# Hybrid gated linear attention and SSD block with adaLN and feed-forward

A Trainium2 kernel in Tile, and a series of changes to it. Each change is traced through the code, then its result is given.

The kernel runs a transformer-style block over 320 tokens: normalised and modulated input, four gated-linear-attention heads, eight SSD groups, a mixing projection and a feed-forward part. Every large product is taken as three float32r matmuls on high and low parts, with weights brought in by `Stream` through the "raw", "whi" and "wlo" tiles and sums kept in four "mm" PSUM tiles. The recurrent work of heads and groups is written as generators that `Background.tick` advances between the matmul blocks, and `Ada` computes the modulation table `mod` in small units beside them. TensorE instructions are kept in code order by `manual_schedule`. The other engines are ordered by tile dependencies, slot releases and the added edges of `now` and `after`.

## The inputs

The reference program's inputs, by name, type and shape:

~~~text
x_prompt: float32 [1, 256, 2048]
x_sample: float32 [8, 8, 2048]
c_prompt: float32 [1, 2048]
c_sample: float32 [8, 2048]
state_gla: float32 [1, 8, 4, 256, 512]
state_ssm: float32 [1, 8, 64, 64, 128]
state_conv: float32 [1, 8, 3, 6144]
w_ada: float32 [1, 2048, 12288]
b_ada: float32 [1, 12288]
w_in: float32 [1, 2048, 20560]
w_gla_gate: float32 [1, 16, 1024]
b_gla_gate: float32 [1, 1024]
gla_norm: float32 [1, 512]
w_gla_proj: float32 [1, 2048, 2048]
conv_w: float32 [1, 4, 6144]
conv_b: float32 [1, 6144]
dt_bias: float32 [1, 64]
A_log: float32 [1, 64]
d_skip: float32 [1, 64]
ssd_norm: float32 [1, 4096]
w_ssd_proj: float32 [1, 4096, 2048]
w_mix_out: float32 [1, 2048, 2048]
w_ffn_in: float32 [1, 2048, 11264]
w_ffn_out: float32 [1, 5632, 2048]
final_norm: float32 [2048]
~~~

## The kernel

This version passes the check below. Parts that the changes do not touch are left out, as marked.

~~~python
from contextlib import ExitStack
import numpy as np
import concourse.bass as bass
import concourse.bacc as bacc
import concourse.tile as tile
from concourse import mybir
from concourse.bass_utils import run_bass_kernel_spmd
F32 = mybir.dt.float32
F32R = mybir.dt.float32r
I32 = mybir.dt.int32
AF = mybir.ActivationFunctionType
ALU = mybir.AluOpType
PSUM = bass.MemoryType.PSUM
DRAM = bass.MemoryType.DRAM
D = 2048
NT = 320
NP = 256
NS = 64
KT = 16
EPS = 1e-6
GH = 4
NG = 8
FFC = (8, 8, 6)
ADA_ORDER = [1, 5, 2, 6, 3, 7] + list(range(8, 24))
NQ = 21
N_S = 10
N_ST = 10
N_N = 5
GATE_Q = 1
FLUSH = 2
SPARE = (8, 16)
AHEAD0 = 4
AHEAD = 4
NORM_SLOTS = (2, 5)
S_AHEAD = 2
GLA_ORDER = ("i5", "i7", "p0", "i6", "i8", "p1", "i10", "i9", "p2", "i11")
C_MASK = 0
C_SEL = 448
C_ROW = 512
C_N = 516
E_ONES = 0
E_IDENT = 128
E_BA = 256
E_N = 352
V_GN = 0
V_SN = 4
V_FN = 36
V_DS = 52
V_CB = 84
V_CW = 132
V_N = 324
def hybrid_kernel(tc, ctx, a, o):
    nc = tc.nc
    V, S, G = nc.vector, nc.scalar, nc.gpsimd
    const = ctx.enter_context(tc.tile_pool(name="const", bufs=1))
    stage = ctx.enter_context(tc.tile_pool(name="stage", bufs=2))
    pool = ctx.enter_context(tc.tile_pool(name="pool", bufs=1))
    psum = ctx.enter_context(tc.tile_pool(name="psum", bufs=1, space=PSUM))
    dram = ctx.enter_context(tc.tile_pool(name="dram", bufs=1, space=DRAM))
    ctx.enter_context(tc.manual_schedule(engines={mybir.EngineType.PE}))
    def qtile(dt=F32, name="q"):
        t = pool.tile([128, 4, NT], dt, tag="q", bufs=NQ, name=name)
        return t
    def stile(shape, dt=F32, name="s"):
        t = pool.tile(shape, dt, tag="s", bufs=N_S, name=name)
        return t
    def ntile(shape, dt=F32, name="n"):
        t = pool.tile(shape, dt, tag="n", bufs=N_N, name=name)
        return t
    def mm_ps():
        t = psum.tile([128, 512], F32, tag="mm", bufs=4, name="mm")
        return t
    def ax_ps(name="ax"):
        t = psum.tile([128, 512], F32, tag="ax", bufs=3, name=name)
        return t
    erl = const.tile([128, E_N], F32)
    cst = const.tile([128, C_N], F32)
    vec = const.tile([128, V_N], F32)
# ... lines 79 to 82 left out
    eps_t = const.tile([128, 1], F32)
    one_t = const.tile([128, 1], F32)
    mod = const.tile([128, 96, 9], F32)
    V.memset(eps_t, EPS)
    V.memset(one_t, 1.0)
    def tt(eng, out, in0, in1, op):
        return eng.tensor_tensor(out=out, in0=in0, in1=in1, op=op)
    def act(out, in_, func, **kw):
        return S.activation(out=out, in_=in_, func=func, **kw)
    class Tensor:
        last = None
        def matmul(self, *args, **kw):
            Tensor.last = nc.tensor.matmul(*args, **kw)
        def transpose(self, *args, **kw):
            Tensor.last = nc.tensor.transpose(*args, **kw)
    T = Tensor()
    def now(x):
        if Tensor.last is not None:
            after(x, Tensor.last)
        return x
    def after(x, y):
        tc.add_manual_dep(x.ins, y.ins.name, mybir.DependencyInfo(mybir.DependencyClass.NoSync, mybir.DependencyReason.DATA),
                          reason="take the buffer no earlier than its data")
    def split(hi, lo, src, eng=V):
        first = S.copy(hi, src)
        return first, tt(eng, lo, src, hi.bitcast(F32), ALU.subtract)
    class Background:
        def __init__(self):
            self.queue = []
            self.wait = 0
        def add(self, gen):
            self.queue.append(gen)
        def tick(self):
            if self.wait > 0:
                self.wait -= 1
                return
            if self.queue:
                try:
                    self.wait = next(self.queue[0]) or 0
                except StopIteration:
                    self.queue.pop(0)
        def drain(self):
            while self.queue:
                self.wait = 0
                self.tick()
    bg = Background()
    def load_raw(src, spare=False):
        if spare:
            raw = pool.tile([128, 1024], F32, tag="q", bufs=NQ, name="araw")
        else:
            raw = stage.tile([128, 1024], F32, tag="raw", bufs=4, name="raw")
        load = nc.sync.dma_start(raw, src)
        if spare:
            now(load)
        return raw
    def split_w(raw):
        whi = stage.tile([128, 1024], F32R, tag="whi", bufs=3, name="whi")
        wlo = stage.tile([128, 1024], F32R, tag="wlo", bufs=3, name="wlo")
        return (whi, wlo), split(whi, wlo, raw)
    class Stream:
        def __init__(self, plan):
            self.plan = plan
            self.raws = []
            self.parts = []
            self.used = 0
            self.hold = []
        def fetch(self, n):
            while len(self.raws) < min(self.used + n, len(self.plan)):
                name, i, q, h = self.plan[len(self.raws)]
                self.raws.append(load_raw(a[name][i, q, :, h * 1024:(h + 1) * 1024]))
        def ahead(self, n):
            self.fetch(n)
            while len(self.parts) < min(self.used + n, len(self.plan)):
                i = len(self.parts)
                part, ops = split_w(self.raws[i])
                self.parts.append(part)
                hold = self.hold.pop(0) if self.hold else None
                for x, y in zip(ops, hold or ()):
                    after(x, y)
        def take(self, name):
            assert self.plan[self.used] == name, (self.plan[self.used], name)
            self.ahead(1)
            self.used += 1
            return self.parts[self.used - 1]
    STAGES = ((0, (0,)), (0, (1,)), (1, (0, 1)), (2, (0, 1)), (3, (0, 1)))
    COLS = (1, 2, 4, 3, 0)
    def win(i):
        return [("w_in", i, q) for q in range(4)]
    def plan():
        p = []
        for w in GLA_ORDER:
            p += win(int(w[1:])) if w[0] == "i" else [("w_gp", int(w[1:]), n) for n in range(4)]
        for g in range(NG):
            base = 12 + 5 * (g // 2)
            if g % 2 == 0:
                p += win(base)
            p += win(base + 1 + 2 * (g % 2))
            p += win(base + 2 + 2 * (g % 2))
            p += [("w_gp", 3, n) for n in range(4)] if g == 0 else [("w_sp", g - 1, n) for n in range(4)]
        for c in range(4):
            p += win(32 + c)
            if c == 0:
                p += [("w_sp", NG - 1, n) for n in range(4)]
            p += win(36 + c)
        p += [("w_mix", n, q) for n in range(4) for q in range(4)]
        c0 = 0
        for nch in FFC:
            p += [("w_fi", c0 + c, q) for c in range(nch) for q in range(4)]
            p += [("w_fo", n, c0 // 2 + q) for n in range(4) for q in range(nch // 2)]
            c0 += nch
        return [("w_in", ci, q, h) for q, halves in STAGES for ci in COLS for h in halves] + [
            w + (h,) for w in p for h in range(2)]
    stream = Stream(plan())
    c_s = const.tile([128, KT, 32], F32)
    V.memset(c_s, 0.0)
    c_raw = stile([128, KT, 9], name="c_raw")
    nc.sync.dma_start(c_raw, a["cT"])
    act(c_s[:, :, 0:9], c_raw, AF.Silu)
    class Ada:
        def __init__(self):
            self.units = []
            for h in range(2):
                for c in (0, 4):
                    self.units += [(a["w_adf"][c // 4, h, u], c, 2 * h, 2, u) for u in range(2)]
            for j, c in enumerate(ADA_ORDER):
                self.units += [(a["w_ada"][j, q], c, 0, 4, q) for q in range(4)]
            self.loaded = []
            self.parts = []
            self.ps = None
            self.hold = None
        def load(self, small=False, spare=False):
            if self.units:
                src, c, b0, nb, q = self.units.pop(0)
                if small:
                    raws = []
                    for h in range(4):
                        raw = stile([128, 512], name="araw")
                        now(nc.sync.dma_start(raw, src[:, h * 512:(h + 1) * 512]))
                        raws.append(raw)
                else:
                    raws = [load_raw(src[:, h * 1024:(h + 1) * 1024], spare or c < 8) for h in range(2)]
                self.loaded.append((c, b0, nb, q, raws))
        def mm(self):
            self.flush()
            if not self.loaded:
                return
            c, b0, nb, q, raws = self.loaded.pop(0)
            if q == 0:
                t = psum.tile([128, 512], F32, tag="ad", bufs=1, name="ad")
                self.ps = t
            w = 128 * nb
            m = 2048 // w
            n = m // len(raws)
            for j in range(m):
                T.matmul(self.ps[32 * (j % 4):32 * (j % 4) + 32, :w], c_s[:, m * q + j, :],
                         raws[j // n][:, (j % n) * w:(j % n) * w + w], start=q == 0 and j < 4,
                         stop=q == nb - 1 and j >= m - 4, tile_position=(0, 32 * (j % 4)))
            if q == nb - 1:
                part = stile([128, 512], name="adap")
                S.copy(part[:, :w], self.ps[:, :w])
                self.parts.append((c, b0, nb, part))
        def flush(self):
            while self.parts:
                c, b0, nb, part = self.parts.pop(0)
                p2 = ax_ps("p2")
                for i in range(nb):
                    T.transpose(p2[:, 128 * i:128 * i + 128], part[:, i * 128:(i + 1) * 128], ident)
                blk = 4 * c + b0
                dst = mod[:, blk:blk + nb, :]
                bias = erl[:, E_BA + blk:E_BA + blk + nb].unsqueeze(2).to_broadcast([128, nb, 9])
                src = pool.tile([128, nb, 9], F32, tag="ada", bufs=1, name="strips")
                V.tensor_reduce(out=src, in_=p2[:, 0:128 * nb].rearrange("p (a j m) -> p a m j", j=4, m=32)[:, :, 0:9],
                                axis=mybir.AxisListType.X, op=ALU.add)
                if c // 4 in (1, 4):
                    x = V.scalar_tensor_tensor(out=dst, in0=src, scalar=1.0, in1=bias, op0=ALU.add, op1=ALU.add)
                else:
                    x = tt(V, dst, src, bias, ALU.add)
                if self.hold:
                    after(x, self.hold)
                    self.hold = None
                if c // 4 == 2:
                    V.tensor_scalar(out=dst, in0=dst, scalar1=0.5, scalar2=None, op0=ALU.mult)
        def busy(self):
            return bool(self.units or self.loaded)
    ada = Ada()
    def block(ps, wh, wl, xh, xl, start, stop):
        T.matmul(ps, wh, xh, start=start, stop=False)
        T.matmul(ps, wh, xl, start=False, stop=False)
        T.matmul(ps, wl, xh, start=False, stop=stop)
    def quad_mm(pss, name, xq, first, last, evac, n_ada, apart, later):
        xh, xl = xq
        if n_ada:
            ada.load()
        for h in range(2):
            wh, wl = stream.take(name + (h,))
            for mb in range(4):
                for k2 in range(2):
                    kk = 2 * h + k2
                    c = k2 * 512 + mb * 128
                    block(pss[mb][:, :NT], wh[:, c:c + 128], wl[:, c:c + 128],
                          xh[:, kk], xl[:, kk], first and kk == 0, last and kk == 3)
                if mb == 0:
                    stream.ahead(1 if apart and last and h == 1 else S_AHEAD)
                if h == 0 and mb == 1 and later is not None:
                    later()
                if last and h == 1 and evac is not None:
                    evac(mb, pss)
                bg.tick()
        if n_ada:
            ada.mm()
    quad_no = [0]
    ada_every = [0]
    def gemm(names, quads, evac, apart=False):
        pss = [mm_ps() for _ in range(4)]
        n = len(names)
        for q in range(n):
            quad_no[0] += 1
            xq = quads(q) if callable(quads) else quads[q]
            quad_mm(pss, names[q], xq, q == 0, q == n - 1, evac,
                    1 if ada_every[0] and len(ada.units) > 4 and quad_no[0] % ada_every[0] == 0 else 0, apart,
                    (lambda: quads(q + 1)) if callable(quads) and q + 1 < n else None)
    def rstd_from(accs, n):
        ps = ax_ps("sum")
        for i, acc in enumerate(accs):
            T.matmul(ps[:, :NT], ones, acc, start=i == 0, stop=i == len(accs) - 1)
        r = ntile([128, NT], name="rstd")
        act(r, ps[:, :NT], AF.Sqrt, scale=1.0 / n, bias=eps_t)
        V.reciprocal(r, r)
        return r
    TOK = ((0, 0), (128, 0), (192, 64))
    def rstd_sums(ps, accs):
        for tb, (t0, _) in enumerate(TOK):
            for i, acc in enumerate(accs):
                T.matmul(ps[:, tb:tb + 1], acc[:, t0:t0 + 128], ones[:, 0:1], start=i == 0, stop=i == len(accs) - 1)
    def rstd_rows(ps, n):
        v = const.tile([128, 3], F32, name="v")
        act(v, ps[:, 0:3], AF.Sqrt, scale=1.0 / n, bias=eps_t)
        V.reciprocal(v, v)
        for tb, (t0, skip) in enumerate(TOK):
            T.matmul(ps[:, 64 + t0 + skip:192 + t0], v[:, tb:tb + 1].to_broadcast([128, 128]), ident[:, skip:],
                     start=True, stop=True)
        return ps[:, 64:64 + NT]
    def sqrt_table(x):
        after(S.preload_act_table_set("sqrt_and_others"), x)
    def sq_acc(acc, src, first, eng):
        if first:
            act(acc, src, AF.Square)
        else:
            s = ntile([128, NT], name="sq")
            act(s, src, AF.Square)
            tt(eng, acc, acc, s, ALU.add)
    def bc_seq(blk):
        return mod[:, blk, 1:9].unsqueeze(2).to_broadcast([128, 8, 8])
    def seqs(t):
        return t[:, NP:NT].rearrange("p (b t) -> p b t", t=8)
    def modulate(f, hi, lo, k, b_sc, b_sh):
        act(f[:, :NP], f[:, :NP], AF.Identity, scale=mod[:, b_sc + k, 0:1], bias=mod[:, b_sh + k, 0:1])
        fs = seqs(f)
        tt(V, fs, fs, bc_seq(b_sc + k), ALU.mult)
        tt(V, fs, fs, bc_seq(b_sh + k), ALU.add)
        return split(hi[:, k], lo[:, k], f)
    dt_tok = const.tile([128, 3, 64], F32)
    cs_tok = const.tile([128, 3, 64], F32)
    nd_tok = const.tile([128, 64], F32)
    dL_tok = const.tile([128, 2, 64], F32)
    dtL_tok = const.tile([64, 64], F32)
    xs_tok = const.tile([128, 512], F32)
    ws = const.tile([128, 8, 64], F32)
    w_pad = [xs_tok, ws]
    ecs_r = const.tile([128, 64], F32)
    cs_d = dram.tile([64, NT], F32)
    def ssd_prep(xd):
        c2 = stile([64, 448], name="cst2")
        now(nc.sync.dma_start(c2, a["cst2"]))
        ee = ntile([64, NT], name="ee")
        act(ee, xd, AF.Abs)
        act(ee, ee, AF.Exp, scale=-1.0)
        eA = const.tile([64, 1], F32)
        now(act(eA, dtv[:, 1:2], AF.Exp))
        zz = ntile([64, NT], name="zz")
        V.tensor_scalar(out=zz, in0=ee, scalar1=2.0, scalar2=None, op0=ALU.add)
# ... lines 364 to 378 left out
        V.tensor_tensor_scan(out=cs, data0=c2[:, 0:NT], data1=dA, initial=0.0, op0=ALU.mult, op1=ALU.add)
        nc.sync.dma_start(cs_d, cs)
        nd = pp
        csp = cs[:, :NP].rearrange("p (c t) -> p c t", t=128)
# ... lines 383 to 413 left out
    def stack_stationary(R):
        hs = stile([96, 4, 128], F32R, name="hs")
        tt(G, hs, R.bitcast(F32).unsqueeze(1).to_broadcast([96, 4, 128]),
           row.unsqueeze(2).to_broadcast([96, 4, 128]), ALU.mult)
        return hs
    def quarter(i):
        return slice(32 * i, 32 * i + 32)
    def stack_v(x, hf):
        m = stile([96, 512], F32R, name="mv")
        src = x[quarter(hf)]
        S.copy(m[quarter(hf)], src)
        S.copy(m[quarter(2)], src)
        tt(V, m[quarter(1 - hf)], src, m[quarter(hf)].bitcast(F32), ALU.subtract)
        return m
    def stack_k(ps, hf, n):
        R = pool.tile([96, n, 128], F32R, tag="k", bufs=3, name="R")
        src = ps[quarter(hf), 0:128 * n].rearrange("p (a b) -> p a b", a=n)
        S.copy(R[quarter(0)], src)
        S.copy(R[quarter(1)], src)
        tt(V, R[quarter(2)], src, R[quarter(hf)].bitcast(F32), ALU.subtract)
        return [stack_stationary(R[:, i]) for i in range(n)]
    ya = [None] * 4
# ... lines 436 to 439 left out
    def gla_gate(H, hd):
        gw = pool.tile([128, 256], F32, tag="k", bufs=3, name="gw")
        nc.sync.dma_start(gw[64:81], a["wg"][hd])
        d64 = ntile([128, NT], name="d64")
        now(nc.sync.dma_start(d64, a["d64"]))
        t3 = qtile(name="ge")
        H.eb, H.enb = eb, enb = t3[:, 0:2], t3[:, 2:4]
# ... lines 447 to 472 left out
    def gla_begin(hd, apart=False):
        H = heads[hd]
        H.hd = hd
        H.gate = gla_gate(H, hd)
        next(H.gate)
        if not apart:
            next(H.gate)
        H.KK = []
        for kb in range(2):
            kkt = pool.tile([128, 1280], F32, tag="q", bufs=NQ, name="KK")
            now(G.memset(kkt[:, 64:128], 0.0))
            now(G.memset(kkt[:, 704:768], 0.0))
            H.KK.append(kkt)
        H.qpad = stile([128, 2, 8, 32], name="qpad")
        now(G.memset(H.qpad, 0.0))
        H.kx = stile([128, 2, 128], name="kx")
        H.kes = H.kx[:, :, 64:128]
        return H
    def gla_qk(H, mb, pss):
        kb = mb % 2
        ps = pss[mb]
        if mb < 2:
            qe, qpad = H.qe, H.qpad
            V.scalar_tensor_tensor(out=qe[:, kb], in0=ps[:, :NT], scalar=1.0 / 16, in1=H.eb[:, kb],
                                   op0=ALU.mult, op1=ALU.mult)
            for hf in range(2):
                G.tensor_copy(qpad[:, kb, 4 * hf:4 * hf + 4, 8 * hf:8 * hf + 8],
                              qe[:, kb, NP + 32 * hf:NP + 32 * hf + 32].rearrange("p (b t) -> p b t", t=8))
            return
        kk, ed, enb = H.KK[kb], H.ed, H.enb
# ... lines 503 to 505 left out
        tt(V, kd, p4, ed[:, kb, :NP].rearrange("p (c t) -> p c t", t=64), ALU.mult)
        tt(V, ke, p4, enb[:, kb, :NP].rearrange("p (c t) -> p c t", t=64), ALU.mult)
        tt(V, H.kes[:, kb], ps[:, NP:NT], enb[:, kb, NP:], ALU.mult)
        tt(V, H.kx[:, kb, 0:64], ps[:, NP:NT], ed[:, kb, NP:], ALU.mult)
        for i in (1, 2, 3):
            G.tensor_scalar(out=kk[:, 256 * (i + 1):256 * (i + 1) + 64 * i],
                            in0=kk[:, 256 * i:256 * i + 64 * i],
                            scalar1=H.eb[:, kb, 64 * i + 63:64 * i + 64], scalar2=None, op0=ALU.mult)
    class States:
        def __init__(self, srcs, dsts):
            self.srcs, self.dsts = srcs, dsts
            self.tiles = []
        def load(self, n):
            while len(self.tiles) < min(len(self.srcs), n):
                st = pool.tile([128, 512], F32, tag="st", bufs=N_ST, name="st")
                now(nc.sync.dma_start(st, self.srcs[len(self.tiles)]))
                self.tiles.append(st)
        def read(self, ps, stationary, n, start, stop):
            self.load(4 * n + 8)
            for j in range(4):
                T.matmul(ps[32 * j:32 * j + 32, :], stationary[j], self.tiles[4 * n + j],
                         start=start, stop=stop, tile_position=(0, 32 * j))
        def update(self, n, j, k, v, apply):
            i = 4 * n + j
            ps = ax_ps("upd")
            T.matmul(ps, k, v, start=True, stop=True)
            apply(self.tiles[i], ps)
            nc.sync.dma_start(self.dsts[i], self.tiles[i])
    def gla_work(H):
        hd, vT, KK, qe, kx = H.hd, H.vT, H.KK, H.qe, H.kx
        order = [(4 * hf + j, kb) for hf in range(2) for kb in range(2) for j in range(4)]
        states = States([a["S_gla"][hd, b, kb] for b, kb in order], [o["gla_s"][hd, b, kb] for b, kb in order])
        yield 6 if hd else 12
        states.load(4)
        yield 4
        psK = ax_ps("kT")
        for kb in range(2):
            T.transpose(psK[0:64, 128 * kb:128 * kb + 128], kx[:, kb, 0:64], ident)
        ps = ax_ps("vT")
        for mb in range(4):
            T.transpose(ps[0:64, 128 * mb:128 * mb + 128], vT[:, mb, NP:], ident)
        S.copy(xs_tok[0:64], ps[0:64])
        hst = [stack_k(psK, hf, 2) for hf in range(2)]
        yield 4
        psA = ax_ps("inter")
        for n in range(4):
            hf, kb = divmod(n, 2)
            if kb == 0:
                mv = stack_v(xs_tok, hf)
            states.read(psA, [H.qpad[:, kb, 4 * hf + j] for j in range(4)], n, n == 0, n == 3)
            yield 1
            for j in range(4):
                tok = NP + 8 * (4 * hf + j) + 7
                def decay(st, ps, kb=kb, tok=tok):
                    V.scalar_tensor_tensor(out=st, in0=st, scalar=H.eb[:, kb, tok:tok + 1], in1=ps,
                                           op0=ALU.mult, op1=ALU.add)
                states.update(n, j, hst[hf][kb][:, j], mv, decay)
                yield 1
        inter = stile([128, 512], name="inter")
        S.copy(inter, psA)
        vt = []
        for tb in range(2):
            ps = ax_ps("vT")
            for mb in range(4):
                T.transpose(ps[:, 128 * mb:128 * mb + 128], vT[:, mb, 128 * tb:128 * tb + 128], ident)
            v = stile([128, 512], name="vtok")
            S.copy(v, ps)
            vt.append(v)
            yield
        att = stile([128, 448], name="att")
        now(G.memset(att, 0.0))
        ps = ax_ps("att")
        for i in range(4):
# ... lines 579 to 602 left out
        for mb in range(4):
            c = slice(128 * mb, 128 * mb + 128)
            ps = ax_ps("o")
            T.matmul(ps[:, 0:256], vt[0][:, c], att[:, 0:256], start=True, stop=False)
            T.matmul(ps[:, 128:256], vt[1][:, c], att[:, 256:384], start=False, stop=True)
            T.matmul(ps[:, 256:320], xs_tok[0:64, c], att[0:64, 384:448], start=True, stop=False)
            T.matmul(ps[:, 256:320], inter[:, c], sel, start=False, stop=True)
            S.copy(oT[:, mb], ps[:, :NT])
            sq_acc(ss, oT[:, mb], mb == 0, G)
            yield
        yield 4
        while H.r is None:
            yield
        rs = rstd_from([ss], 512)
# ... lines 617 to 623 left out
        for kb in range(2):
# ... lines 625 to 629 left out
            S.copy(fs, ps)
            nc.sync.dma_start(o["gla_p"][hd, kb], fs)
    def accumulate(acc_q, mb, ps, first):
        dst = acc_q[:, mb]
        if first:
            S.copy(dst, ps[:, :NT])
        else:
            tt(V, dst, dst, ps[:, :NT], ALU.add)
    def project(w, g, hl, acc_q, first, name):
        for n in range(4):
            if first:
                yt = qtile(name=name)
                acc_q[n] = yt
            gemm([(w, g, n)], [hl], lambda mb, pss, n=n: accumulate(acc_q[n], mb, pss[mb], first))
    def gla_proj(H):
        project("w_gp", H.hd, (H.hi, H.lo), ya, H.hd == 0, "ya")
    nc.sync.dma_start(erl, a["erl"])
    xq = []
    for q in range(4):
        x = qtile(name="x")
        nc.sync.dma_start(x, a["xT"][:, 4 * q:4 * q + 4])
        xq.append(x)
    for _ in range(4):
        ada.load()
    acc = ntile([128, NT], name="ss")
    for k in range(KT):
        sq_acc(acc, xq[k // 4][:, k % 4], k == 0, V)
    r1 = rstd_from([acc], D)
    def normed(q, h):
        part = xq[q][:, 2 * h:2 * h + 2]
        return tt(V, part, part, r1.unsqueeze(1).to_broadcast([128, 2, NT]), ALU.mult)
# ... lines 661 to 666 left out
    dtv = const.tile([64, 2], F32)
    now(nc.sync.dma_start(dtv, a["dtv"]))
    hq = []
    def next_h(q, ks):
        if q == len(hq):
            hi = qtile(F32R, name="hh")
            lo = qtile(F32R, name="hl")
            hq.append((hi, lo))
        hi, lo = hq[q]
        for k in ks:
            ops = modulate(xq[q][:, k], hi, lo, k, 16 + 4 * q, 4 * q)
        return ops
# ... lines 679 to 684 left out
    glr = const.tile([128, NT], F32)
    V.memset(glr[64:96], 1.0)
    stream.hold = [None, next_h(0, (0, 1))]
    for si, (q, halves) in enumerate(STAGES):
# ... lines 689 to 696 left out
        if si == 4:
# ... lines 698 to 703 left out
            V.tensor_scalar(out=xd, in0=m_ps[0:64, :NT], scalar1=dtv[:, 0:1], scalar2=None, op0=ALU.add)
        for ci in COLS:
            dst = cols[ci]
            stream.fetch(len(halves) + 4)
            if si == 4 and ci == 2:
                gla_begin(0)
            pss = [mm_ps() for _ in range(4)]
            for n, h in enumerate(halves):
                wh, wl = stream.take(("w_in", ci, q, h))
                for mb in range(4):
                    for k2 in range(2):
                        kk = 2 * h + k2
                        c = k2 * 512 + mb * 128
                        block(pss[mb][:, :NT], wh[:, c:c + 128], wl[:, c:c + 128], hi[:, kk], lo[:, kk],
                              n == 0 and k2 == 0, n == len(halves) - 1 and k2 == 1)
                    if n == len(halves) - 1:
                        if mb == 0:
                            stream.ahead(2)
                        accumulate(dst, mb, pss[mb], si == 0)
                    slot += 1
                    if si < 4 and slot in NORM_SLOTS[:len(nh)]:
                        now(normed(nq, nh[NORM_SLOTS.index(slot)]))
                    if len(ada.units) > 64 and len(ada.loaded) < AHEAD:
                        ada.load()
                    if done < n_units and (done + 1) * (slots - spare) <= slot * n_units:
                        ada.mm()
                        done += 1
                    elif si < 4 and slot == slots - spare + FLUSH:
                        ada.flush()
                        next_h(nq, [2 * h + k for h in nh for k in range(2)])
                        if si == 3:
                            mraw = qtile(name="mraw").rearrange("p a b -> p (a b)")
                            now(nc.sync.dma_start(mraw, a["w_misc"]))
                            mhi = qtile(F32R, name="mhi").rearrange("p a b -> p (a b)")
                            mlo = qtile(F32R, name="mlo").rearrange("p a b -> p (a b)")
# ... lines 739 to 741 left out
    H = heads[0]
# ... lines 743 to 745 left out
    H = gla_begin(1)
# ... lines 747 to 753 left out
    def gla_qk_gemm(hd):
        H = gla_begin(hd, True)
        def quads(q):
            if q == GATE_Q:
                next(H.gate, None)
            return hq[q]
        gemm(win(3 * hd), quads, lambda mb, pss: gla_qk(H, mb, pss))
    def gla_v_gemm(hd):
        H = heads[hd]
        H.vT = qtile(name="vT")
        gemm(win(3 * hd + 1), hq, lambda mb, pss: S.copy(H.vT[:, mb], pss[mb][:, :NT]))
    def gla_r_gemm(hd):
        H = heads[hd]
        r = qtile(name="r")
        def evac(mb, pss):
            act(r[:, mb], pss[mb][:, :NT], AF.Silu)
            if mb == 3:
                H.r = r
        gemm(win(3 * hd + 2), hq, evac)
    def gla_next(hd):
        bg.drain()
        bg.add(gla_work(heads[hd]))
        gla_proj(heads[hd - 1])
    gla_r_gemm(1)
    gla_v_gemm(2)
    gla_next(1)
    bg.add(ssd_prep(xd))
    gla_qk_gemm(2)
    gla_r_gemm(2)
    gla_next(2)
    gla_v_gemm(3)
    gla_qk_gemm(3)
    gla_next(3)
    gla_r_gemm(3)
    prev = heads[3]
    ada_every[0] = 2
    def conv_evac(ck, dst, cvs, cvo):
        def f(mb, pss):
            ps = pss[mb]
            u = stile([128, 352], name="u")
            us = u[:, 259:347].rearrange("p (b t) -> p b t", t=11)
            first = S.copy(u[:, 3:259], ps[:, :NP])
            after(G.memset(u[:, 0:3], 0.0), first)
            after(G.tensor_copy(us[:, :, 0:3], cvs[:, mb].rearrange("p (b t) -> p b t", t=3)), first)
            S.copy(us[:, :, 3:11], seqs(ps))
            G.tensor_copy(cvo[:, mb, 0:3], u[:, 256:259])
            G.tensor_copy(cvo[:, mb, 3:27].rearrange("p (b t) -> p b t", t=3), us[:, :, 8:11])
            i = 4 * ck + mb
            cw = V_CW + 4 * i
            av = ntile([128, 352], name="cacc")
            V.tensor_scalar(out=av[:, 0:344], in0=u[:, 0:344], scalar1=vec[:, cw:cw + 1],
                            scalar2=vec[:, V_CB + i:V_CB + i + 1], op0=ALU.mult, op1=ALU.add)
            for k in (1, 2, 3):
                V.scalar_tensor_tensor(out=av[:, 0:344], in0=u[:, k:k + 344], scalar=vec[:, cw + k:cw + k + 1],
                                       in1=av[:, 0:344], op0=ALU.mult, op1=ALU.add)
            act(dst[:, mb, :NP], av[:, 0:256], AF.Silu)
            act(seqs(dst[:, mb]), av[:, 259:347].rearrange("p (b t) -> p b t", t=11)[:, :, 0:8], AF.Silu)
            if mb == 3:
                nc.sync.dma_start(o["conv_o"][ck], cvo)
        return f
    def conv_gemm(ck, wi, name):
        cvs = pool.tile([128, 4, 24], F32, tag="cvs", bufs=1, name="cvs")
        now(nc.sync.dma_start(cvs, a["conv_s"][ck]))
        cvo = pool.tile([128, 4, 27], F32, tag="cvo", bufs=1, name="cvo")
        dst = qtile(name=name)
        gemm(win(wi), hq, conv_evac(ck, dst, cvs, cvo))
        return dst
    def bc8(x):
        return x.unsqueeze(2).to_broadcast([x.shape[0], 8, 64])
    def v8(x):
        return x.rearrange("p (h d) -> p h d", d=64)
    class SsdGroup:
        pass
    def ssd_work(W):
# ... lines 828 to 830 left out
        states = States([a["S_ssm"][g, b] for b in range(8)], [o["ssm_s"][g, b] for b in range(8)])
        states.load(4)
        csb = []
        for i in range(2):
            t = qtile(name="csb")
            src = bass.AP(tensor=cs_d.tensor, offset=cs_d.offset + (8 * g + 4 * i) * NT,
                          ap=[[0, 128], [NT, 4], [1, NT]])
            now(nc.sync.dma_start(t, src))
            csb.append(t)
        cpad = pool.tile([128, 8, 32], F32, tag="k", bufs=3, name="cpad")
        now(G.memset(cpad, 0.0))
        for hf in range(2):
            G.tensor_copy(cpad[:, 4 * hf:4 * hf + 4, 8 * hf:8 * hf + 8],
                          Cc[:, NP + 32 * hf:NP + 32 * hf + 32].rearrange("p (b t) -> p b t", t=8))
        ecs = pool.tile([128, 8, 8], F32, tag="ecs", bufs=1, name="ecs")
        for i in range(2):
            act(ecs[:, 4 * i:4 * i + 4], csb[i][:, :, NP + 7::8], AF.Exp)
        yield 4
        ps = ax_ps("bT")
        T.transpose(ps[0:64, 0:128], Bc[:, NP:], ident)
        hst = [stack_k(ps, hf, 1)[0] for hf in range(2)]
        yield 4
        ps = ax_ps("xT")
        for mb in range(4):
            T.transpose(ps[0:64, 128 * mb:128 * mb + 128], xs[:, mb, NP:], ident)
        xl = stile([64, 512], name="xl")
        tt(V, v8(xl), v8(ps[0:64]), bc8(dtL_tok[:, hsl]), ALU.mult)
        tt(V, v8(xs_tok[0:64]), v8(ps[0:64]), bc8(dt_tok[0:64, 2, hsl]), ALU.mult)
        yield 4
        psA = ax_ps("inter")
        for hf in range(2):
            mv = stack_v(xl, hf)
            states.read(psA, [cpad[:, 4 * hf + j] for j in range(4)], hf, hf == 0, hf == 1)
            for j in range(4):
                st = states.tiles[4 * hf + j]
                tt(G, v8(st), v8(st), bc8(ecs[:, :, 4 * hf + j]), ALU.mult)
            yield 1
            for j in range(4):
                states.update(hf, j, hst[hf][:, j], mv, lambda st, ps: tt(V, st, st, ps, ALU.add))
                yield 1
        inter = stile([128, 512], name="inter")
        tt(V, v8(inter), v8(psA), bc8(ecs_r[:, hsl]), ALU.mult)
        ps = ax_ps("cb")
        T.matmul(ps[:, 0:256], Bc[:, 0:128], Cc[:, 0:256], start=True, stop=True)
        T.matmul(ps[:, 256:384], Bc[:, 128:256], Cc[:, 128:256], start=True, stop=True)
        T.matmul(ps[0:64, 384:448], Bc[:, 256:320], Cc[:, 256:320], start=True, stop=True)
        cb = stile([128, 448], name="cb")
        tt(V, cb[:, 0:384], ps[:, 0:384], mask[:, 0:384], ALU.mult)
        tt(V, cb[0:64, 384:448], ps[0:64, 384:448], mask[0:64, 384:448], ALU.mult)
        wt = ws[0:64]
        for i in range(2):
            now(tt(V, wt[:, 4 * i:4 * i + 4], csb[i][0:64, :, NP:],
                   cs_tok[0:64, 2, 8 * g + 4 * i:8 * g + 4 * i + 4].unsqueeze(2).to_broadcast([64, 4, 64]),
                   ALU.subtract))
# ... lines 885 to 913 left out
        S.copy(fs, ps)
        nc.sync.dma_start(o["ssm_p"][g], fs)
        def weights(h):
            cbr = csb[h // 4][:, h % 4]
            hh = 8 * g + h
            w = pool.tile([128, 384], F32, tag="w", bufs=4, name="w")
            now(act(w[:, 0:128], cbr[:, 0:128], AF.Relu, scale=-1.0, bias=cs_tok[:, 0, hh:hh + 1]))
            now(act(w[:, 128:256], cbr[:, 128:256], AF.Relu, scale=-1.0, bias=nd_tok[:, hh:hh + 1]))
            now(act(w[:, 256:384], cbr[:, 128:256], AF.Relu, scale=-1.0, bias=cs_tok[:, 1, hh:hh + 1]))
            act(w, w, AF.Exp, scale=-1.0)
            tt(G, w, w, cb[:, 0:384], ALU.mult)
            return w
        ahead = [weights(0), weights(1)]
        yield 4
        for j in range(4):
# ... lines 929 to 932 left out
            for cols, lhs, rhs, first in (
                    (slice(0, 256), xdt[0], lambda e: w[e][:, 0:256], True),
                    (slice(128, 256), xdt[1], lambda e: w[e][:, 256:384], False),
                    (slice(256, 320), xs_tok, lambda e: ws[:, 2 * j + e], True),
                    (slice(256, 320), inter, lambda e: sel, False)):
                for e in range(2):
                    h = 2 * j + e
                    T.matmul(ps[64 * e:64 * e + 64, cols], lhs[:, 64 * h:64 * h + 64], rhs(e), start=first,
                             stop=not first, tile_position=(0, 64 * e))
            i = 4 * g + j
            V.scalar_tensor_tensor(out=xs[:, j], in0=xs[:, j], scalar=vec[:, V_DS + i:V_DS + i + 1],
                                   in1=ps[:, :NT], op0=ALU.mult, op1=ALU.add)
            yield 4
    def ssd_finish(W):
        g, xs = W.g, W.xs
        while not W.zdone:
            yield
        ss = ntile([128, NT], name="ss")
        for j in range(4):
            tt(V if j == 3 else G, xs[:, j], xs[:, j], W.z[:, j], ALU.mult)
            sq_acc(ss, xs[:, j], j == 0, V)
        yield 8
# ... lines 955 to 963 left out
    def ssd_proj(W):
        project("w_sp", W.g, (W.hi, W.lo), yb, W.g == 0, "yb")
    ya_d = dram.tile([4, 128, 4, NT], F32)
    bcm = None
    wprev = None
    for g in range(NG):
# ... lines 970 to 972 left out
        W = SsdGroup()
# ... lines 974 to 980 left out
        def evac_z(mb, pss):
            act(W.z[:, mb], pss[mb][:, :NT], AF.Silu)
            W.zdone = mb == 3
# ... lines 984 to 995 left out
        def evac_a(mb, pss, m=m):
            t = ntile([128, NT], name="th")
            act(t, pss[mb][:, :NT], AF.Tanh, scale=0.5)
            V.scalar_tensor_tensor(out=m[:, mb], in0=t, scalar=1.0, in1=m[:, mb], op0=ALU.add, op1=ALU.mult)
# ... lines 1000 to 1005 left out
        def evac_b(mb, pss, m=m, c=c, hi=hi, lo=lo):
            t = ntile([128, NT], name="th")
            act(t, pss[mb][:, :NT], AF.Tanh, scale=0.5)
            V.scalar_tensor_tensor(out=yb[c][:, mb], in0=t, scalar=1.0, in1=yb[c][:, mb],
                                   op0=ALU.add, op1=ALU.mult)
            tt(V, m[:, mb], m[:, mb], yb[c][:, mb], ALU.add)
            split(hi[:, mb], lo[:, mb], m[:, mb])
        gemm(win(36 + c), hq, evac_b)
        mq.append((hi, lo))
    def residual(dst, ps, blk):
        V.scalar_tensor_tensor(out=dst[:, :NP], in0=ps[:, :NP], scalar=mod[:, blk, 0:1], in1=dst[:, :NP],
                               op0=ALU.mult, op1=ALU.add)
        t = pool.tile([128, 8, 8], F32, tag="rs", bufs=2, name="rt")
        tt(V, t, seqs(ps), bc_seq(blk), ALU.mult)
        return tt(V, seqs(dst), seqs(dst), t, ALU.add)
    def last_apart(accs, src, i):
        if i < KT - 1:
            sq_acc(accs[0], src, i == 0, G if i == 12 else V)
            return None
        sq = ntile([128, NT], name="sq")
        accs.append(sq)
        return act(sq, src, AF.Square)
    x1, xf = [], []
    def scale2(f, k, n=3):
        act(f[:, k, :NP], x1[n][:, k, :NP], AF.Identity, scale=mod[:, 64 + 4 * n + k, 0:1])
        tt(V, seqs(f[:, k]), seqs(x1[n][:, k]), bc_seq(64 + 4 * n + k), ALU.mult)
# ... lines 1032 to 1039 left out
        def evac_m(mb, pss, x=x, n=n, f=f):
            done = residual(x[:, mb], pss[mb], 32 + 4 * n + mb)
            sq = last_apart(accs2, x[:, mb], 4 * n + mb)
            if n == 3:
                if mb == 0:
                    sqrt_table(done)
                if mb == 3:
                    stream.hold = [(sq, done)]
                return
            scale2(f, mb, n)
# ... lines 1050 to 1061 left out
    def ada_end():
        yield 2
        ada.flush()
# ... lines 1065 to 1097 left out
            def evac_f(mb, pss, c=c):
                if mb < 2:
                    return
                i = 2 * c + mb - 2
                hi, lo = aq[i // 4]
                t = ntile([128, NT], name="sg")
                act(t, pss[mb - 2][:, :NT], AF.Silu)
                tt(V, t, t, pss[mb][:, :NT], ALU.mult)
                split(hi[:, i % 4], lo[:, i % 4], t)
            gemm([("w_fi", c0 + c, q) for q in range(4)], next_h2, evac_f)
        for n in range(4):
            def evac_o(mb, pss, n=n, pi=pi):
                x = x1[n][:, mb]
                done = residual(x, pss[mb], 80 + 4 * n + mb)
                if pi == len(FFC) - 1 and n == 3 and mb == 0:
                    sqrt_table(done)
                if pi == len(FFC) - 1:
                    last_apart(accs3, x, 4 * n + mb)
                    S.mul(x, x, vec[:, V_FN + 4 * n + mb:V_FN + 4 * n + mb + 1])
# ... lines 1117 to 1126 left out
def _pack(w):
    k, n = w.shape
    return np.ascontiguousarray(
        w.reshape(k // 512, 4, 128, n // 512, 512).transpose(3, 0, 2, 1, 4)).reshape(n // 512, k // 512, 128, 2048)
def _cols(v):
    return np.ascontiguousarray(v.reshape(-1, 128).T)
# ... lines 1133 to 1156 left out
def _conv_blocks():
    order = []
    for gp in range(4):
        g0, g1 = 2 * gp, 2 * gp + 1
        order += [32 + g0, 40 + g0, 32 + g1, 40 + g1]
        order += [4 * g0 + i for i in range(4)] + [4 * g1 + i for i in range(4)]
    return np.array(order)
def kernel(**inputs):
# ... lines 1165 to 1218 left out
    a = {k: nc.dram_tensor(k, v.shape, mybir.dt.from_np(v.dtype), kind="ExternalInput").ap()
         for k, v in arr.items()}
    o = {k: nc.dram_tensor(k, s, F32, kind="ExternalOutput").ap() for k, s in outs.items()}
# ... lines 1222 to 1242 left out
~~~

## The check

Each version is built for the chip and then run in the instruction-level simulator with its race detector on. The run must end, and the outputs must be finite and agree with the reference within bounds. A version can fail by a data race (a PSUM bank conflict among them), a semaphore race, a deadlock, NaN or inf, wrong values, a read of memory that it has not written, or a refusal by the build. The simulator fills memory that was never written with NaN and refuses most reads of bytes that still belong to an earlier tile. Tile gives a tile its slot at its first write; tiles of one tag take their slots in the order in which the code first writes them, while other ready work may be reordered; a deadlock over slots is found when the kernel is built.

## Change 1, to the kernel above

~~~diff
--- before.py
+++ after.py
@@ -786,7 +786,7 @@
     gla_next(3)
     gla_r_gemm(3)
     prev = heads[3]
-    ada_every[0] = 2
+    ada_every[0] = 4
     def conv_evac(ck, dst, cvs, cvo):
         def f(mb, pss):
             ps = pss[mb]
~~~

The change raises `ada_every[0]` from 2 to 4, so `quad_mm` loads and multiplies one adaLN unit in every fourth quad instead of every second. Two things are to be checked: whether every `mod` block that `residual` and `scale2` read has been written by `ada.flush` earlier in the code, and whether the units still in `ada.units` after the quads are all consumed by the code around `ada_end`.

`Ada` builds 8 + 22 * 4 = 96 units, and the stage loop loads only while `len(ada.units) > 64`, so 64 units, for `c` 8 to 23, are left after it. `GLA_ORDER` makes 40 quads before `ada_every[0]` is set. The groups then make 112, and `win(32 + c)`, `win(36 + c)` and the last `w_sp` projection 36, so `quad_no` is 188 when `w_mix` begins. One unit in four quads gives 37 units.

`evac_m` calls `scale2(f, mb, n)`, which reads `mod[:, 64 + 4 * n + k, 0:1]`. For `n` = 0 that is `c` = 16, units 33 to 36, flushed in quad 188. For `n` = 1 it is `c` = 17, units 37 to 40. Its evacuation in quad 196 precedes that quad's `ada.mm()`, so only 38 units have run, and `flush` has not written block 68. `scale2` reads bytes of `mod` that nothing has filled.

`ada_end` is defined after the `w_mix` loop. Whatever it consumes comes after this read.

Verdict: it reads memory that it has not written, or goes out of bounds.

Result: the version read memory that it had not written, or went out of bounds.

~~~text
RuntimeError: Attempt to read data for sbuf tensor mod_76 (id: 11) accessed memory that's uninitialized
~~~

## Change 2, to the kernel above

~~~diff
--- before.py
+++ after.py
@@ -106,14 +106,17 @@
     def split(hi, lo, src, eng=V):
         first = S.copy(hi, src)
         return first, tt(eng, lo, src, hi.bitcast(F32), ALU.subtract)
+    UNIT = "unit"
     class Background:
         def __init__(self):
             self.queue = []
             self.wait = 0
         def add(self, gen):
             self.queue.append(gen)
-        def tick(self):
-            if self.wait > 0:
+        def tick(self, unit=False):
+            if self.wait == UNIT and not unit:
+                return
+            if self.wait != UNIT and self.wait > 0:
                 self.wait -= 1
                 return
             if self.queue:
@@ -165,7 +168,7 @@
             self.used += 1
             return self.parts[self.used - 1]
     STAGES = ((0, (0,)), (0, (1,)), (1, (0, 1)), (2, (0, 1)), (3, (0, 1)))
-    COLS = (1, 2, 4, 3, 0)
+    COLS = (1, 0, 2, 3, 4)
     def win(i):
         return [("w_in", i, q) for q in range(4)]
     def plan():
~~~

The change gives `Background.tick` a `unit` argument and a `UNIT` wait value, and reorders `COLS` so that `gla_begin(0)` is called before the third column rather than the second. Two things are to be checked: whether the "q" tiles, first written in the new order, all find slots among `NQ`, and whether `tick` and `drain` still advance every generator given the wait values actually yielded.

In stage 0, `accumulate(dst, mb, pss[mb], si == 0)` copies into all five column tiles, and later stages only add to them. All five therefore hold slots before `gla_begin(0)` in any order of `COLS`. That call sits in stage 4, where the other columns first-write no "q" tile: `hq[3]` was modulated in stage 3 from blocks of `c` = 3 and 7, so the first 32 units are spent and `len(ada.units) > 64` is false. Eight `hh` and `hl` tiles, five columns, two `KK`, `ge`, and even `mraw`, `mhi` and `mlo` make 19 against `NQ` = 21, which leaves two, enough for the one tile that holds `H.qe` and `H.ed` in the lines left out. `plan` and the stage loop both walk `COLS`, so the names in `take` match.

The printed generators yield integers or nothing, no line of the diff yields `UNIT`, and `next(self.queue[0]) or 0` turns nothing into 0. `self.wait == UNIT` is therefore never true, and `self.wait != UNIT and self.wait > 0` reduces to a plain countdown. `drain` sets `self.wait = 0` before each `self.tick()`, so every such call resumes the first generator until the queue is empty.

Verdict: it passes the check.

Result: the version passed the check.

## Change 3, to the kernel above

~~~diff
--- before.py
+++ after.py
@@ -515,6 +515,7 @@
         def __init__(self, srcs, dsts):
             self.srcs, self.dsts = srcs, dsts
             self.tiles = []
+            self.stored = 0
         def load(self, n):
             while len(self.tiles) < min(len(self.srcs), n):
                 st = pool.tile([128, 512], F32, tag="st", bufs=N_ST, name="st")
@@ -530,12 +531,16 @@
             ps = ax_ps("upd")
             T.matmul(ps, k, v, start=True, stop=True)
             apply(self.tiles[i], ps)
-            nc.sync.dma_start(self.dsts[i], self.tiles[i])
+            self.store(i - 1)
+        def store(self, n):
+            while self.stored < n:
+                now(nc.sync.dma_start(self.dsts[self.stored], self.tiles[self.stored]))
+                self.stored += 1
     def gla_work(H):
         hd, vT, KK, qe, kx = H.hd, H.vT, H.KK, H.qe, H.kx
         order = [(4 * hf + j, kb) for hf in range(2) for kb in range(2) for j in range(4)]
         states = States([a["S_gla"][hd, b, kb] for b, kb in order], [o["gla_s"][hd, b, kb] for b, kb in order])
-        yield 6 if hd else 12
+        yield 6 if hd else 2
         states.load(4)
         yield 4
         psK = ax_ps("kT")
~~~

The change moves the state stores out of `States.update` into `States.store`, called with `i - 1`, and shortens the first wait of head 0's `gla_work` from 12 to 2. Two things are to be checked: whether the "st" tiles awaiting a store and those `load` requests fit in `N_ST` slots, and whether every tile, through the last of each `States`, is stored to its `dsts` entry.

`update` ends with `self.store(i - 1)`, and `store` runs `while self.stored < n`, so after update `i` the tiles 0 to i - 2 have their stores. `read` calls `self.load(4 * n + 8)` when the last update was 4n - 1. The tiles still in use or being loaded are then 4n - 2 to 4n + 7, which is ten, and `N_ST` is 10. The first `read` needs eight. The shorter wait of head 0 moves the start and leaves these counts alone, so the slots fit.

The last update of a GLA `States` has `i` = 15 and calls `store(14)`, which reaches tile 13. In `ssd_work` the last has `i` = 7, and `store(6)` reaches tile 5. The diff removes the direct `nc.sync.dma_start(self.dsts[i], self.tiles[i])` and adds no other call of `store`.

Tiles 14 and 15 are, by `order`, sequences 6 and 7 with `kb` = 1 of each head; tiles 6 and 7 are sequences 6 and 7 of each group. Those parts of `o["gla_s"]` and `o["ssm_s"]` are never written and keep the NaN fill.

Verdict: it produces NaN or inf.

Result: the version produced NaN or inf.

~~~text
output 0 (1, 256, 2048): relative error 3.077e-06 (under 2e-2 is asked for); farthest at (0, 155, 1264): -5.190143585205078 for -5.190179824829102
output 1 (8, 8, 2048): relative error 2.510e-06 (under 2e-2 is asked for); farthest at (5, 6, 546): 2.7983040809631348 for 2.798339605331421
output 2 (1, 1, 4, 256, 512): relative error 3.273e-06 (under 2e-2 is asked for); farthest at (0, 0, 2, 93, 109): -106.20551300048828 for -106.20587158203125
output 3 (1, 1, 64, 64, 128): relative error 7.607e-06 (under 2e-2 is asked for); farthest at (0, 0, 10, 44, 122): 6.808767795562744 for 6.808894634246826
output 4 (1, 1, 3, 6144): relative error 1.728e-06 (under 2e-2 is asked for); farthest at (0, 0, 2, 5133): -4.658106327056885 for -4.658121585845947
[cut]
~~~
